# A change to a kernel

A Trainium2 kernel in raw Bass. Each change is traced through the code before it is run; then its result is given, and at the end why.

## The inputs

From the reference program:

~~~python
D_MODEL = 2048
BATCH = 1
SEQ = 256
DEPTH = 1
ML_HEADS = 8
ML_QK_DIM = D_MODEL // 2 // ML_HEADS
ML_V_DIM = D_MODEL // ML_HEADS
ML_QK_WIDTH = ML_HEADS * ML_QK_DIM
ML_WIDTH = ML_HEADS * ML_V_DIM
GATE_SOFTCAP = 15.0
DN_HEADS = 16
DN_HEAD_DIM = D_MODEL // DN_HEADS
DN_WIDTH = DN_HEADS * DN_HEAD_DIM
CONV_WIDTH = 4
CHUNK = 64
NORM_EPS = 1e-6
IN_SIZES = (ML_QK_WIDTH, ML_QK_WIDTH, ML_WIDTH, ML_WIDTH, ML_WIDTH, ML_HEADS, ML_HEADS,
            3 * DN_WIDTH, DN_WIDTH, DN_HEADS, DN_HEADS,
            D_MODEL, D_MODEL)
IN_DIM = sum(IN_SIZES)
OUT_DIM = ML_WIDTH + DN_WIDTH
GRID_W = 64
CTX_LEN = 256
MIX_WIDTH = D_MODEL
DA_HEADS = 8
DA_QK_DIM = 64
DA_V_DIM = 2 * DA_QK_DIM
DA_WIDTH = DA_HEADS * DA_V_DIM
NA_HEADS = 8
NA_HEAD_DIM = 128
NA_WIDTH = NA_HEADS * NA_HEAD_DIM
NA_WIN_ROWS = 8
NA_WIN_COLS = 16
Q_BLOCK = 128
ROPE_BASE = 10000.0
SUBLN_EPS = 1e-5
IN_COLS = 4 * DA_WIDTH + 4 * NA_WIDTH
NA_OFF = 4 * DA_WIDTH
_drawn_inputs = setup_inputs
def setup_inputs(seed=0):
    out = dict(first_inputs(seed))
    for name, value in second_inputs(seed + 1).items():
        if name != "x":
            out[name + "_2"] = value
    return out
def setup_inputs(seed=0):
    import zlib
    import numpy as np
    out = dict(_drawn_inputs(seed))
    spreads = {}
    factors = {'ml_i_bias': 8.0,
     'ml_norm_w': 8.0,
     'dn_norm_w': 4.661,
     'norm_g_2': 8.0,
     'b_mod_2': 4.325,
     'lam_q1_2': 64.0,
     'lam_k1_2': 64.0,
     'lam_q2_2': 6.157,
     'lam_k2_2': 5.509,
     'subln_g_2': 36.472,
     'rpb_2': 8.0,
     'final_g_2': 8.449}
    for name, (base, spread) in spreads.items():
        noise = np.random.default_rng([zlib.crc32(name.encode()), seed]).standard_normal(out[name].shape)
        drawn = base * np.exp(spread * noise) if base else spread * noise
        out[name] = __import__('jax').numpy.asarray(drawn.astype(out[name].dtype))
    for name, factor in factors.items():
        out[name] = (out[name] * factor).astype(out[name].dtype)
    return out
~~~

## The kernel

This version passes the check below. Parts that the changes do not touch are left out, as marked.

~~~python
from collections import namedtuple
from contextlib import ExitStack
import concourse.bass as bass
from concourse import mybir
F32 = mybir.dt.float32
F32R = mybir.dt.float32r
ALU = mybir.AluOpType
ACT = mybir.ActivationFunctionType
AX = mybir.AxisListType.X
T = 256
D = 2048
KT = D // 128
NEG = -1.0e30
KB = 1024
NW, MLW, NG, CV, CC, BM, DNW, SUB, CONV, VCOLS = 0, 16, 32, 48, 64, 80, 128, 129, 130, 322
# ... lines 16 to 27 left out
    for half in range(2):
# ... lines 29 to 32 left out
    for half in range(2):
# ... lines 34 to 59 left out
def end(kind, n):
    return LAST[NUMBER[kind, n]]
class Steps:
    def __init__(self, sem, steps):
        self.sem, self.place, self.count = sem, {s: i for i, s in enumerate(steps)}, 0
        assert len(self.place) == len(steps)
    def at(self, step, k=0):
        return self.sem, k * len(self.place) + self.place[step] + 1
    def inc(self, step, k=0):
        self.count += 1
        assert self.at(step, k)[1] == self.count, (step, k, self.count)
        return self.sem, 1
def timetable():
    plan = {s: [] for s in range(-1, NS)}
    def steps(stage, first, count, rate=1.0):
        for k in range(count):
# ... lines 76 to 87 stand in the diff
            steps("mod", 128 + 18 * g + 2 * i, 1)
        steps("mod", 128 + 18 * g + 17, 1)
    for half in range(2):
        steps(("ml", half), end("mlv", 2 * half + 1) + 1, 7)
# ... lines 92 to 113 left out
def hybrid_program(nc, A, out):
    with ExitStack() as ctx:
        def sb(name, shape, dt=F32):
            return ctx.enter_context(nc.sbuf_tensor(name, shape, dt))
# ... lines 118 to 131 left out
        def pad(n, k):
            return (n, [128, k * 256], F32)
        ident = sb("ident", [128, 128])
        ones = sb("ones", [128, 128])
        mask0 = sb("mask0", [128, 256])
        lmask = sb("lmask", [128, 7, 128])
        perm = sb("perm", [128, 128])
        cosT = sb("cosT", [128, 256])
# ... lines 140 to 148 stand in the diff
        colBe = sb("colBe", [128, 2, 16])
        colNB = sb("colNB", [128, 2, 16])
# ... lines 151 to 169 left out
        U = overlay(32 * KB,
# ... lines 171 to 175 left out
        R = overlay(80 * KB,
                    [("qk", [128, 8, T], F32), ("vv", [128, 4, T], F32),
                     ("yth", [128, 2, 4, T], F32),
                     ("E", [128, 4, 384], F32), ("PT", [128, 4, 384], F32), ("NT", [128, 4, 384], F32),
                     ("NM", [128, 2, 4, 128], F32), ("X", [128, 2, 4, 128], F32),
# ... lines 181 to 189 stand in the diff
                     ("yacc", [128, 2, D], F32)],
                    [("qT", [128, 8, T], F32), ("kT", [128, 8, T], F32), ("vml", [128, 2, D], F32),
                     ("hA", [128, 2, D], F32),
# ... lines 193 to 203 left out
        Z = overlay(16 * KB,
# ... lines 205 to 209 left out
                    [("fg", [128, D], F32), ("gmat", [128, 2, 128], F32)])
        uH, uL, hH, hL = U["uH"], U["uL"], R["hH"], R["hL"]
        oaH, oaL, obH, obL = (U[n] for n in ("oaH", "oaL", "obH", "obL"))
# ... lines 213 to 219 stand in the diff
        OA, qT2, kTaC, vaC, kTbC, vbC = (R[n] for n in ("OA", "qT2", "kTaC", "vaC", "kTbC", "vbC"))
        OB2, SGb, xhat = R["OB2"], R["SGb"], R["xhat"]
        hfin, res, growb = R["hfin"], R["res"], R["growb"]
        wmr, macc, cin, fw = (Z["wm0"], Z["wm1"]), Z["macc"], Z["cin"], Z["fw"]
        E1, E2, att, aT, bias = (Z[n] for n in ("E1", "E2", "att", "aT", "bias"))
        fg, gmat = Z["fg"], Z["gmat"]
        W1, U1, R2 = (E[:, :, 128 * i:128 * i + 128] for i in range(3))
        zth = yth[:, 0, :, :].rearrange("p (a b) t -> p a (b t)", a=2)
        ztmp = yth[:, 1, :, :].rearrange("p (a b) t -> p a (b t)", a=2)
# ... lines 229 to 234 stand in the diff
        out_rows = out.rearrange("b (t p) d -> p (b t) d", p=128)
        rpb = A["rpb_by_offset"]
        mul, add, sub, mx, mn = ALU.mult, ALU.add, ALU.subtract, ALU.max, ALU.min
        def f32(ap):
            return ap.bitcast(F32)
# ... lines 240 to 243 left out
        def half(bank, j):
            return bank[:, 256 * j:256 * j + 256]
        def sem(name):
            return ctx.enter_context(nc.semaphore(name))
        def steps(name, *names):
            return Steps(sem(name), names)
        x_in = [sem(f"x_in{n}") for n in range(4)]
        ident_in, vcol_in, rb_in, wsm_in = (sem(n + "_in") for n in ("ident", "vcol", "rb", "wsm"))
# ... lines 252 to 260 left out
        nx_act = steps("nx_act", "warm", "s0", "s1", "s2", "s3", "sqrt", "x1")
# ... lines 262 to 266 left out
        TU, THB, THA, TCTX, THX, TOA, TOB = 0, 8, 16, 24, 32, 40, 44
        def claim(e, bank, b, freed, *known):
            if bank[b] is not None and bank[b] not in known:
                e.wait_ge(*bank[b])
            bank[b] = freed
# ... lines 272 to 284 left out
        def turn_act(e, base, H, pairs, scale, shift, *free):
            for k in range(pairs):
# ... lines 287 to 290 left out
                for j in range(2):
                    c = 2 * k + j
                    a = e.activation(H[:, c, :], half(SB[k % 4], j), ACT.Identity, scale=scale(c),
                                     bias=shift(c) if shift else 0.0)
                a.then_inc(*tr_act.inc("h", base + k))
                yield
        def turn_dve(e, base, H, L, pairs, scale, shift):
            for k in range(pairs):
# ... lines 299 to 311 left out
                else:
                    for j, name in enumerate(("k", "l")):
                        c = 2 * k + j
# ... lines 315 to 435 stand in the diff
            e.tensor_scalar(colBe[:, :, :], colBe[:, :, :], 1.0, None, add).then_inc(*g_dve.inc("b1"))
            e.wait_ge(*g_dve.at("b1"))
# ... lines 438 to 490 stand in the diff
            e.reciprocal(o, o).then_inc(*says.inc("inv"))
            e.wait_ge(*says.at("inv"))
# ... lines 493 to 521 left out
            e.tensor_scalar(xin[:, 0, :], xin[:, 0, :], st[:, 4:5], None, mul).then_inc(*nx_dve.inc("x0"))
        cond_act = steps("cond_act", "e")
        cond_dve = steps("cond_dve", "a", "r", "s")
        def condition_act(e):
            e.activation(csil[:, :], vcol[:, CV:CV + 32], ACT.Exp, scale=-1.0).then_inc(*cond_act.inc("e"))
            yield
        def condition_dve(e):
# ... lines 529 to 532 left out
            e.reciprocal(csil[:, :], csil[:, :]).then_inc(*cond_dve.inc("r"))
            e.wait_ge(*cond_dve.at("r"))
            e.tensor_tensor(csil[:, :], csil[:, :], vcol[:, CV:CV + 32], mul).then_inc(*cond_dve.inc("s"))
            yield
# ... lines 537 to 556 stand in the diff
            n, kind = divmod(r, 3)
            banks = GB[2 * (r % 2):2 * (r % 2) + 2]
            y, th = yth[:, 0], yth[:, 1]
            e.wait_ge(*slot.at("mm", end("qkv", r)))
            if r == 0:
                e.wait_ge(*init.at("taps"))
            else:
                e.wait_ge(*cv_dve.at("dst", r - 1))
            for j in range(4):
                a = e.activation(y[:, j, :], half(banks[j // 2], j % 2), ACT.Identity,
                                 scale=col(CONV + 144 + 16 * kind + 4 * n + j), bias=0.0)
# ... lines 568 to 573 left out
            if kind < 2:
# ... lines 575 to 582 left out
                for b in range(2):
                    e.activation(sq[:, 2 * b:2 * b + 2, :], SB[2 + b][:, :], ACT.Ln,
                                 bias=eps[:, 0:1]).then_inc(*l2_act.inc(f"ln{b}", m))
# ... lines 586 to 649 left out
        def chain_turns():
# ... lines 651 to 671 stand in the diff
                if h == 0:
                    e.wait_ge(*l2_pool.at("n", 2 * n + 1))
                claim(e, bank, a, qd_dve.at(f"p{h}", n))
                claim(e, bank, a + 1, qd_dve.at(f"p{h}", n), qd_dve.at(f"p{h - 2}", n) if h >= 2 else None)
                e.matmul(SB[a][:, :], qk[:, 4 + h, 0:128], qk[:, h::4, :], start=True, stop=True, skip_group_check=True)
                e.matmul(SB[a + 1][:, 0:256], qk[:, 4 + h, 128:256], qk[:, h::4, 128:256], start=True, stop=True,
                         skip_group_check=True).then_inc(*qd_pe.inc(f"k{h}", n))
# ... lines 679 to 717 left out
            for h in range(4):
                m = e.matmul(SB[0][:, 128 * h:128 * h + 128], XT[:, 0, h, :], vt[:, 0, h, :], start=True, stop=True,
                             skip_group_check=True)
# ... lines 721 to 724 left out
            for h in range(4):
                m = e.matmul(SB[1][:, 128 * h:128 * h + 128], NT[:, h, 128:256], W1[:, h, :], start=True, stop=True,
                             skip_group_check=True)
# ... lines 728 to 731 left out
            for h in range(4):
                m = e.matmul(SB[2][:, 128 * h:128 * h + 128], XT[:, 1, h, :], R2[:, h, :], start=True, stop=True,
                             skip_group_check=True)
            m.then_inc(*qd_pe.inc("u", n))
            claim(e, bank, 3, qd_dve.at("o0", n))
            for h in range(4):
                m = e.matmul(SB[3][:, 128 * h:128 * h + 128], PT[:, h, 0:128], U1[:, h, :], start=True, stop=True,
                             skip_group_check=True)
            m.then_inc(*qd_pe.inc("o0", n))
            yield
            e.wait_ge(*qd_dve.at("U2", n))
            claim(e, bank, 0, qd_dve.at("o1", n))
            for h in range(4):
                o = SB[0][:, 128 * h:128 * h + 128]
                e.matmul(o, PT[:, h, 128:256], U1[:, h, :], start=True, stop=False, skip_group_check=True)
                m = e.matmul(o, PT[:, h, 256:384], U2[:, h, :], start=False, stop=True, skip_group_check=True)
# ... lines 748 to 759 stand in the diff
            for i in range(2):
                e.wait_ge(*qd_pe.at(f"x{i}", n))
                e.activation(X[:, i], SB[2 * i][:, :], ACT.Copy).then_inc(*qd_act.inc(f"x{i}", n))
            yield
            for turn in chain_turns():
                for i, s, l in turn:
                    b = 2 ** l
                    if s == "z" and i:
                        e.wait_ge(*qd_pe.at(f"z{l}1", n))
# ... lines 769 to 781 left out
            e.wait_ge(*qd_pe.at("o1", n))
# ... lines 783 to 789 left out
            e.activation(r, r, ACT.Ln, scale=1.0 / 128, bias=eps[:, 0:1]).then_inc(*qd_act.inc("ln", n))
            e.wait_ge(*qd_act.at("ln", n))
# ... lines 792 to 812 stand in the diff
                a, b = (SB[0], SB[1]) if h % 2 == 0 else (SB[2], SB[3])
                e.wait_ge(*qd_pe.at(f"k{h}", n))
                if h == 0:
                    e.wait_ge(*qd_act.at("E", n))
# ... lines 817 to 838 left out
            be = [colBe[:, i, 4 * n:4 * n + 4].unsqueeze(2).to_broadcast([128, 4, 128]) for i in range(2)]
# ... lines 840 to 842 left out
            e.wait_ge(*qd_pe.at("r", n))
            e.tensor_tensor(R2, four(SB[1]), vt[:, 1], add).then_inc(*qd_dve.inc("R", n))
            yield
            e.wait_ge(*qd_pe.at("u", n))
            e.tensor_tensor(U2[:, :, :], four(SB[2]), be[1], mul).then_inc(*qd_dve.inc("U2", n))
# ... lines 848 to 850 left out
            for i, b in ((0, 3), (1, 0)):
                e.tensor_tensor(OB[:, i, 512 * n:512 * n + 512].rearrange("p (h c) -> p h c", h=4), four(SB[b]),
# ... lines 853 to 858 stand in the diff
            e.wait_ge(*qd_dve.at("p3", n))
# ... lines 860 to 902 left out
        gb_act, yb_dve = steps("gb_act", "t0", "t1"), steps("yb_dve", "y0", "y1")
        def gate_b_act(e, n, banks):
            if n:
                e.wait_ge(*yb_dve.at("y1", n - 1))
            else:
                e.wait_ge(*tr_dve.at("l", THB + 7))
            for i in range(2):
                e.activation(thb[:, i, :], banks[i][:, :], ACT.Tanh, scale=0.5).then_inc(*gb_act.inc(f"t{i}", n))
        def out_b_dve(e, n, banks):
            e.wait_ge(*gb_act.at("t1", n))
            for i in range(2):
                e.scalar_tensor_tensor(out=yacc[:, i, 512 * n:512 * n + 512], in0=thb[:, i, :], scalar=1.0,
                                       in1=banks[i][:, :], op0=add, op1=mul).then_inc(*yb_dve.inc(f"y{i}", n))
# ... lines 916 to 922 stand in the diff
            if kind == "mlv":
                return vml[:, j, 512 * m:512 * m + 512]
            return (qT if kind == "mlq" else kT)[:, 4 * m + 2 * j:4 * m + 2 * j + 2, :]
        def ml_copy_act(e, kind, m, banks):
            e.activation(ml_to(kind, m, 0), banks[0][:, :], ACT.Copy).then_inc(*ml_act.inc("c", ML[kind, m]))
        def ml_copy_dve(e, kind, m, banks):
            e.tensor_copy(ml_to(kind, m, 1), banks[1][:, :]).then_inc(*ml_dve.inc("c", ML[kind, m]))
        def ml_pe(e, bank, hf):
            for k in range(5):
# ... lines 932 to 939 stand in the diff
                    v = [vml[:, i, 256 * h:256 * h + 256] for i in range(2)]
                    e.wait_ge(*mq_dve.at("p", h))
                    claim(e, bank, 2, mv_dve.at("d0", h))
                    claim(e, bank, 3, mv_dve.at("d1", h))
                    for o, l, r, a, b in ((SB[2][:, 0:256], p[:, 0:128], v[0], True, True),
# ... lines 945 to 949 left out
                        m = e.matmul(o, l, r, start=a, stop=b, skip_group_check=True)
                    m.then_inc(*mv_pe.inc("o", h))
# ... lines 952 to 963 stand in the diff
                if k:
                    h = 4 * hf + k - 1
# ... lines 966 to 969 left out
                if k < 4:
                    h = 4 * hf + k
                    e.wait_ge(*mq_dve.at("e", h))
                    e.activation(Em[:, h % 2, :], Em[:, h % 2, :], ACT.Exp).then_inc(*mq_act.inc("x", h))
# ... lines 974 to 978 left out
            e.activation(s, s, ACT.Exp, scale=-0.5).then_inc(*mn_act.inc("rs", hf))
            yield
        def mlstm_dve(e, hf):
            for k in range(5):
# ... lines 983 to 987 left out
                        e.tensor_copy(den[:, i, h:h + 1], SB[2 + i][:, 256:257]).then_inc(*mv_dve.inc(f"d{i}", h))
# ... lines 989 to 1004 stand in the diff
            a, b = 4 * hf, 4 * hf + 4
# ... lines 1006 to 1010 left out
            e.scalar_tensor_tensor(out=x, in0=d, scalar=-1.0, in1=d, op0=mul, op1=mx).then_inc(*mn_dve.inc("ab", hf))
            e.wait_ge(*mn_dve.at("ab", hf))
            e.tensor_tensor(x, x, colEn[:, :, a:b], mx).then_inc(*mn_dve.inc("mx", hf))
            e.wait_ge(*mn_dve.at("mx", hf))
# ... lines 1015 to 1305 left out
        KC = {(u.kind, u.n): k for k, u in enumerate(
# ... lines 1307 to 1836 left out
        def _(e):
# ... lines 1838 to 1843 left out
            stages = {"u": turn_dve(e, TU, uH, uL, 8, lambda c: col(NW + c), None), "gates": gates_dve(e),
# ... lines 1845 to 1856 left out
            for s in range(NS):
# ... lines 1858 to 1860 left out
                take_turns(stages, s)
# ... lines 1862 to 1875 stand in the diff
                if s == end("ga", 0):
                    gate_a_pool(e)
                if s == end("sb", 1):
# ... lines 1879 to 1881 left out
        def _(e):
            bank = [None] * 4
            e.wait_ge(ident_in, 16)
            stages = {"u": turn_pe(e, bank, TU, xin, 8, nx_dve.at("x0"), nx_act.at("x1")), "gates": gates_pe(e, bank),
# ... lines 1886 to 1900 left out
def _constants(np):
    f = np.float32
    ident = np.eye(128, dtype=f)
    s, t = np.arange(128)[:, None], np.arange(256)[None, :]
    mask0 = np.where(t < s, f(NEG), f(0)).astype(f)
# ... lines 1906 to 1925 left out
def kernel(**inputs):
# ... lines 1927 to 1934 left out
    arrays["c_vcol"] = np.ascontiguousarray(np.concatenate([
# ... lines 1936 to 1946 stand in the diff
    off = np.arange(64)[None, :] - np.arange(64)[:, None] + 15
    wide = np.pad(a["rpb_2"][0], ((0, 0), (0, 0), (48, 48)))
    arrays["rpb_by_offset"] = np.ascontiguousarray(wide[:, :, off + 48])
# ... lines 1950 to 1959 left out
~~~

## The check

Each version is built for the chip and then run in the instruction-level simulator with its race detector on. The run must end, and the outputs must be finite and agree with the reference within bounds. A version can fail by a data race, a semaphore race, a deadlock, NaN or inf, wrong values, a read of memory that it has not written, or a refusal by the build. The simulator fills memory that was never written with NaN and refuses most reads of bytes that still belong to an earlier tile.

## Change 1, to the kernel above

~~~diff
--- before.py
+++ after.py
@@ -76,12 +76,13 @@
             plan[first + int(k / rate)].append(stage)
     steps("u", -1, 3, 100)
     steps("u", 0, 5)
-    steps("gates", 5, 23, 1.0)
+    steps("gates", 5, 13, 1.0)
     steps("cond", 60, 2)
     for k in range(12):
         steps(("cv", k), end("qkv", k), 9 if k % 3 < 2 else 6)
     for n in range(4):
-        steps(("quad", n), end("qkv", 3 * n + 2) + 6, 27, 1.2)
+        steps(("quad", n), end("qkv", 3 * n + 2) + 6, 1)
+        steps(("quad", n), end("qkv", 3 * n + 2) + 7, 27, 1.2)
     steps("hb", end("dnz", 3) + 2, 8, 1.2)
     for g in range(12):
         for i in range(8):
@@ -140,9 +141,7 @@
         sinT = sb("sinT", [128, 256])
         nmask = sb("nmask", [128, 64])
         vcol = sb("vcol", [128, VCOLS])
-        rb = sb("rb", [16, 4])
-        rowG = sb("rowG", [16, 256])
-        rowM = sb("rowM", [8, 256])
+        rb = sb("rb", [128, 4])
         colA = sb("colA", [128, 2, 8])
         colEn = sb("colEn", [128, 2, 8])
         colG = sb("colG", [128, 2, 16])
@@ -181,9 +180,9 @@
                      ("XT", [128, 2, 4, 128], F32), ("Yp", [128, 2, 4, 128], F32),
                      ("vt", [128, 2, 4, 128], F32), ("U2", [128, 4, 128], F32),
                      ("sq", [128, 4, T], F32), ("OB", [128, 2, D], F32)],
-                    [pad("p8", 20), ("s_junk", [128, D], F32), ("wsm", [128, KT, 48], F32),
-                     ("wsH", [128, KT, 48], F32R), ("wsL", [128, KT, 48], F32R),
-                     ("gsm", [128, 2, 48], F32), ("rw", [16, 14, 256], F32)],
+                    [pad("p8", 20), ("wsm", [128, KT, 48], F32), ("wsH", [128, KT, 128], F32R),
+                     ("wsL", [128, KT, 128], F32R), ("rw", [128, 12, 256], F32)],
+                    [pad("p9", 31), ("s_junk", [128, D], F32)],
                     [pad("p1", 64), ("xin", [128, 2, D], F32)],
                     [("hH", [128, KT, T], F32R), ("hL", [128, KT, T], F32R), pad("p2", 16),
                      ("thb", [128, 2, 512], F32), ("tmp", [128, 2, 512], F32), pad("p3", 8),
@@ -213,7 +212,7 @@
         kTaX, vaX, kTbX, vbX = (U[n] for n in ("kTaX", "vaX", "kTbX", "vbX"))
         qk, vv, yth, E, PT, NT, NM = (R[n] for n in ("qk", "vv", "yth", "E", "PT", "NT", "NM"))
         X, XT, Yp, vt, U2, sq, OB = (R[n] for n in ("X", "XT", "Yp", "vt", "U2", "sq", "OB"))
-        s_junk, wsm, wsH, wsL, gsm, rw, xin = (R[n] for n in ("s_junk", "wsm", "wsH", "wsL", "gsm", "rw", "xin"))
+        s_junk, wsm, wsH, wsL, rw, xin = (R[n] for n in ("s_junk", "wsm", "wsH", "wsL", "rw", "xin"))
         thb, yacc = R["thb"], R["yacc"]
         qT, kT, vml, hA, mth, mtmp, Em, PTm = (R[n] for n in ("qT", "kT", "vml", "hA", "mth", "mtmp", "Em", "PTm"))
         hres, tha = R["hres"], R["tha"]
@@ -229,6 +228,8 @@
         GB = [ctx.enter_context(nc.psum_tensor(f"GB{i}", [128, 512], F32)) for i in range(4)]
         SB = [ctx.enter_context(nc.psum_tensor(f"SB{i}", [128, 512], F32)) for i in range(4)]
         h1d = nc.dram_tensor("h1_spill", [128, 2, D], F32).ap()
+        rowGd = nc.dram_tensor("decay_rows", [16, 256], F32).ap()
+        rowMd = nc.dram_tensor("maximum_rows", [8, 256], F32).ap()
         weights = {n: A[k].rearrange("a (kt p) c -> p (a kt) c", p=128) for n, k in (
             ("w_in", "w_in"), ("w_out", "w_out"), ("w_in2", "w_in_2"), ("w_out2", "w_out_2"), ("w_mod", "w_mod_2"))}
         x_rows = A["x"].rearrange("b (t p) d -> p (b t) d", p=128)
@@ -315,121 +316,95 @@
                         e.scalar_tensor_tensor(out=L[:, c, :], in0=half(SB[k % 4], j), scalar=scale(c),
                                                in1=f32(H[:, c, :]), op0=mul, op1=sub).then_inc(*tr_dve.inc(name, base + k))
                 yield
-        g_pe = steps("g_pe", "g", "t0", "t1", "t2", "tc")
-        g_act = steps("g_act", "wsH", "g0", "g1", "be", "ti", "tf", "me", "ml", "E", "de", "dl", "A")
-        g_dve = steps("g_dve", "wsL", "b1", "b2", "be", "rb", "ta", "ti", "tf",
-                      "ma", "mb", "mq", "mc", "ms", "mr", "mp", "mo", "f", "B", "A", "M", "rowM", "x",
-                      "da", "db", "dq", "dc", "ds", "dr", "dp", "do", "sp", "na", "g", "rowG",
-                      "colA", "colEn", "colG")
+        IG, FG, EG, BG, AG = slice(0, 8), slice(32, 40), slice(64, 72), slice(64, 80), slice(96, 112)
+        TT, SS, IP, YY, WW, CC_, LL, FF, BB, MM, QQ, GB_ = range(12)
+        zero = steps("zero", "H", "Q", "L")
+        g_pe = steps("g_pe", "g", "tb", "tc")
+        g_act = steps("g_act", "H0", "H1", "t", "gb", "ip", "be", "me", "ml", "A", "E")
+        g_dve = steps("g_dve", "L0", "L1", "rb", "s", "sa", "ma", "b1", "b2", "be", "mb", "mq", "mc", "ms", "mr", "mp", "mo",
+                      "f", "B", "sp", "na", "g", "rowG", "a", "M", "rowM", "x", "colA", "colEn", "colG")
+        rows_out = sem("rows_out")
+        def spread(ap, k):
+            return ap[:, :, 64 * k:64 * k + 64].rearrange("p t (g c) -> p t g c", g=2)[:, :, :, 0:8 + 8 * k]
+        def dense(ap, k):
+            return ap[:, :, 16 * k:16 + 32 * k].rearrange("p t (g c) -> p t g c", g=2)
         def gates_pe(e, bank):
             yield
-            e.wait_ge(*g_dve.at("wsL"))
+            e.wait_ge(*g_dve.at("L1"))
             e.wait_ge(*tr_dve.at("l", TU + 7))
-            for i in range(2):
-                claim(e, bank, i, g_act.at(f"g{i}"))
-                n = 0
-                for k in range(KT):
-                    for a, w in ((uH, wsH), (uL, wsH), (uH, wsL)):
-                        m = e.matmul(SB[i][:, 0:48], a[:, k, 128 * i:128 * i + 128], w[:, k, :],
-                                     start=n == 0, stop=n == 3 * KT - 1, skip_group_check=True)
-                        n += 1
+            claim(e, bank, 0, g_dve.at("sa"))
+            for k in range(KT):
+                for n, (a, w) in enumerate(((uH, wsH), (uL, wsH), (uH, wsL))):
+                    m = e.matmul(SB[0][:, 0:256], w[:, k, :], a[:, k, :], start=k == 0 and n == 0,
+                                 stop=k == KT - 1 and n == 2, skip_group_check=True)
             m.then_inc(*g_pe.inc("g"))
             yield
             yield
-            yield
-            e.wait_ge(*g_act.at("g1"))
-            for b, (c, n, freed) in enumerate(((0, 8, g_act.at("ti")), (8, 8, g_act.at("tf")), (32, 16, g_dve.at("ta")))):
-                claim(e, bank, b, freed, g_act.at("g0"), g_act.at("g1"))
-                for i in range(2):
-                    m = e.transpose(SB[b][0:n, 128 * i:128 * i + 128], gsm[:, i, c:c + n], ident[:, :])
-                m.then_inc(*g_pe.inc(f"t{b}"))
-            for _ in range(18):
-                yield
+            e.wait_ge(*g_act.at("gb"))
+            claim(e, bank, 1, g_act.at("be"))
+            for i in range(2):
+                m = e.transpose(SB[1][:, 16 * i:16 * i + 16], rw[BG, GB_, 128 * i:128 * i + 128], ident[BG, BG])
+            m.then_inc(*g_pe.inc("tb"))
+            for _ in range(9):
+                yield
+            e.wait_ge(*g_act.at("E"))
+            e.wait_ge(*zero.at("Q"))
             claim(e, bank, 3, g_dve.at("colG"))
-            e.wait_ge(*g_dve.at("rowG"))
-            e.wait_ge(*g_act.at("E"))
-            for i in range(2):
-                e.transpose(SB[3][:, 16 * i:16 * i + 8], rw[0:8, 9, 128 * i:128 * i + 128], ident[0:8, 0:8])
-                e.transpose(SB[3][:, 32 + 16 * i:40 + 16 * i], rw[0:8, 11, 128 * i:128 * i + 128], ident[0:8, 0:8])
-                m = e.transpose(SB[3][:, 64 + 16 * i:80 + 16 * i], rowG[:, 128 * i:128 * i + 128], ident[0:16, 0:16])
+            for i in range(2):
+                m = e.transpose(SB[3][:, 128 * i:128 * i + 128], rw[:, QQ, 128 * i:128 * i + 128], ident[:, :])
             m.then_inc(*g_pe.inc("tc"))
             yield
         def gates_act(e):
             e.wait_ge(wsm_in, 16)
-            e.activation(wsH[:, :, :], wsm[:, :, :], ACT.Copy).then_inc(*g_act.inc("wsH"))
-            yield
+            e.wait_ge(*zero.at("H"))
+            for k in range(2):
+                e.activation(spread(wsH, k), dense(wsm, k), ACT.Copy).then_inc(*g_act.inc(f"H{k}"))
+            yield
+            yield
+            e.wait_ge(*g_dve.at("rb"))
             e.wait_ge(*g_pe.at("g"))
-            for i in range(2):
-                e.activation(gsm[:, i, :], SB[i][:, 0:48], ACT.Copy).then_inc(*g_act.inc(f"g{i}"))
-            yield
-            yield
-            e.wait_ge(*g_act.at("g1"))
-            e.activation(colBe[:, :, :], gsm[:, :, 16:32], ACT.Exp, scale=-1.0).then_inc(*g_act.inc("be"))
-            yield
-            e.wait_ge(*g_dve.at("rb"))
-            e.wait_ge(*g_pe.at("t1"))
-            e.activation(rw[0:8, 0, :], SB[0][0:8, 0:256], ACT.Tanh, scale=1.0 / 15.0, bias=rb[0:8, 0:1]).then_inc(*g_act.inc("ti"))
-            e.activation(rw[0:8, 1, :], SB[1][0:8, 0:256], ACT.Tanh, scale=1.0 / 15.0, bias=rb[0:8, 1:2]).then_inc(*g_act.inc("tf"))
-            yield
-            yield
+            e.activation(rw[:, TT, :], SB[0][:, 0:256], ACT.Tanh, scale=1.0 / 15.0, bias=rb[:, 0:1]).then_inc(*g_act.inc("t"))
+            e.activation(rw[BG, GB_, :], SB[0][BG, 0:256], ACT.Copy).then_inc(*g_act.inc("gb"))
+            e.wait_ge(*g_act.at("t"))
+            e.activation(rw[FG, IP, :], rw[IG, TT, :], ACT.Copy, scale=15.0).then_inc(*g_act.inc("ip"))
+            yield
+            e.wait_ge(*g_pe.at("tb"))
+            e.activation(colBe[:, :, :], SB[1][:, 0:32].rearrange("p (i n) -> p i n", i=2), ACT.Exp,
+                         scale=-1.0).then_inc(*g_act.inc("be"))
             e.wait_ge(*g_dve.at("ma"))
-            e.activation(rw[0:8, 3, :], rw[0:8, 3, :], ACT.Exp, scale=-1.0).then_inc(*g_act.inc("me"))
+            e.activation(rw[:, YY, :], rw[:, YY, :], ACT.Exp, scale=-1.0).then_inc(*g_act.inc("me"))
+            yield
             yield
             yield
             e.wait_ge(*g_dve.at("mb"))
-            e.activation(rw[0:8, 5, :], rw[0:8, 4, :], ACT.Ln).then_inc(*g_act.inc("ml"))
+            e.activation(rw[:, CC_, :], rw[:, WW, :], ACT.Ln).then_inc(*g_act.inc("ml"))
+            e.activation(rb[:, 3:4], rb[:, 3:4], ACT.Exp).then_inc(*g_act.inc("A"))
+            yield
             yield
             yield
             yield
             e.wait_ge(*g_dve.at("x"))
-            e.activation(rw[0:8, 11, :], rw[0:8, 11, :], ACT.Exp, scale=-1.0).then_inc(*g_act.inc("E"))
-            yield
-            yield
-            yield
-            yield
-            e.wait_ge(*g_dve.at("da"))
-            e.activation(rw[:, 3, :], rw[:, 3, :], ACT.Exp, scale=-1.0).then_inc(*g_act.inc("de"))
-            yield
-            yield
-            e.wait_ge(*g_dve.at("db"))
-            e.activation(rw[:, 5, :], rw[:, 4, :], ACT.Ln).then_inc(*g_act.inc("dl"))
-            yield
+            e.wait_ge(*zero.at("Q"))
+            e.activation(rw[EG, QQ, :], rw[FG, BB, :], ACT.Exp, scale=-1.0).then_inc(*g_act.inc("E"))
+            yield
+        def gates_dve(e):
+            def r(k):
+                return rw[:, k, :]
+            e.wait_ge(*zero.at("L"))
+            for k in range(2):
+                e.wait_ge(*g_act.at(f"H{k}"))
+                e.tensor_tensor(spread(wsL, k), dense(wsm, k), f32(spread(wsH, k)), sub).then_inc(*g_dve.inc(f"L{k}"))
             e.wait_ge(rb_in, 16)
-            e.activation(rb[:, 3:4], rb[:, 3:4], ACT.Exp).then_inc(*g_act.inc("A"))
-            yield
-            yield
-            yield
-            yield
-        def log1p_dve(e, t, r, x, dst):
-            a, b, c = r(3), r(4), r(5)
-            e.scalar_tensor_tensor(out=a, in0=x, scalar=-1.0, in1=x, op0=mul, op1=mx).then_inc(*g_dve.inc(t + "a"))
-            yield
-            yield
-            e.wait_ge(*g_act.at(t + "e"))
-            e.tensor_scalar(b, a, 1.0, None, add).then_inc(*g_dve.inc(t + "b"))
-            yield
-            yield
-            e.wait_ge(*g_act.at(t + "l"))
-            e.tensor_scalar(dst, b, 1.0, None, ALU.is_equal).then_inc(*g_dve.inc(t + "q"))
-            e.wait_ge(*g_dve.at(t + "q"))
-            e.tensor_tensor(c, c, dst, add).then_inc(*g_dve.inc(t + "c"))
-            e.wait_ge(*g_dve.at(t + "c"))
-            e.scalar_tensor_tensor(out=dst, in0=b, scalar=-1.0, in1=dst, op0=add, op1=add).then_inc(*g_dve.inc(t + "s"))
-            e.wait_ge(*g_dve.at(t + "s"))
-            e.reciprocal(dst, dst).then_inc(*g_dve.inc(t + "r"))
-            yield
-            e.wait_ge(*g_dve.at(t + "r"))
-            e.tensor_tensor(c, c, dst, mul).then_inc(*g_dve.inc(t + "p"))
-            e.wait_ge(*g_dve.at(t + "p"))
-            e.tensor_tensor(dst, c, a, mul).then_inc(*g_dve.inc(t + "o"))
-        def gates_dve(e):
-            def r8(k):
-                return rw[0:8, k, :]
-            def r16(k):
-                return rw[:, k, :]
-            e.wait_ge(*g_act.at("wsH"))
-            e.tensor_tensor(wsL[:, :, :], wsm[:, :, :], f32(wsH[:, :, :]), sub).then_inc(*g_dve.inc("wsL"))
-            yield
+            e.tensor_scalar(rb[:, 0:1], rb[:, 0:1], 1.0 / 15.0, None, mul).then_inc(*g_dve.inc("rb"))
+            yield
+            yield
+            e.wait_ge(*g_act.at("t"))
+            e.tensor_scalar(r(SS), r(TT), 15.0, None, mul).then_inc(*g_dve.inc("s"))
+            e.wait_ge(*g_dve.at("s"))
+            e.wait_ge(*g_act.at("gb"))
+            e.tensor_scalar(rw[AG, SS, :], SB[0][AG, 0:256], rb[AG, 2:3], None, add).then_inc(*g_dve.inc("sa"))
+            e.wait_ge(*g_dve.at("sa"))
+            e.scalar_tensor_tensor(out=r(YY), in0=r(SS), scalar=-1.0, in1=r(SS), op0=mul, op1=mx).then_inc(*g_dve.inc("ma"))
             yield
             yield
             e.wait_ge(*g_act.at("be"))
@@ -438,53 +413,63 @@
             e.reciprocal(colBe[:, :, :], colBe[:, :, :]).then_inc(*g_dve.inc("b2"))
             e.wait_ge(*g_dve.at("b2"))
             e.tensor_scalar(colNB[:, :, :], colBe[:, :, :], -1.0, None, mul).then_inc(*g_dve.inc("be"))
-            yield
-            e.wait_ge(rb_in, 16)
-            e.tensor_scalar(rb[:, 0:2], rb[:, 0:2], 1.0 / 15.0, None, mul).then_inc(*g_dve.inc("rb"))
-            e.wait_ge(*g_pe.at("t2"))
-            e.tensor_scalar(r16(2), SB[2][0:16, 0:256], rb[:, 2:3], None, add).then_inc(*g_dve.inc("ta"))
-            e.wait_ge(*g_act.at("ti"))
-            e.tensor_scalar(r8(0), r8(0), 15.0, None, mul).then_inc(*g_dve.inc("ti"))
-            e.wait_ge(*g_act.at("tf"))
-            e.tensor_scalar(r8(1), r8(1), 15.0, None, mul).then_inc(*g_dve.inc("tf"))
-            yield
-            e.wait_ge(*g_dve.at("tf"))
-            yield from log1p_dve(e, "m", r8, r8(1), r8(6))
+            e.wait_ge(*g_act.at("me"))
+            e.tensor_scalar(r(WW), r(YY), 1.0, None, add).then_inc(*g_dve.inc("mb"))
+            yield
+            yield
+            e.wait_ge(*g_act.at("ml"))
+            e.tensor_scalar(r(LL), r(WW), 1.0, None, ALU.is_equal).then_inc(*g_dve.inc("mq"))
+            e.wait_ge(*g_dve.at("mq"))
+            e.tensor_tensor(r(CC_), r(CC_), r(LL), add).then_inc(*g_dve.inc("mc"))
+            e.wait_ge(*g_dve.at("mc"))
+            e.scalar_tensor_tensor(out=r(LL), in0=r(WW), scalar=-1.0, in1=r(LL), op0=add, op1=add).then_inc(*g_dve.inc("ms"))
+            e.wait_ge(*g_dve.at("ms"))
+            e.reciprocal(r(LL), r(LL)).then_inc(*g_dve.inc("mr"))
+            yield
+            e.wait_ge(*g_dve.at("mr"))
+            e.tensor_tensor(r(CC_), r(CC_), r(LL), mul).then_inc(*g_dve.inc("mp"))
+            e.wait_ge(*g_dve.at("mp"))
+            e.tensor_tensor(r(LL), r(CC_), r(YY), mul).then_inc(*g_dve.inc("mo"))
+            yield
             e.wait_ge(*g_dve.at("mo"))
-            e.scalar_tensor_tensor(out=r8(7), in0=r8(1), scalar=0.0, in1=r8(6), op0=mn, op1=sub).then_inc(*g_dve.inc("f"))
+            e.scalar_tensor_tensor(out=rw[FG, FF, :], in0=rw[FG, SS, :], scalar=0.0, in1=rw[FG, LL, :], op0=mn,
+                                   op1=sub).then_inc(*g_dve.inc("f"))
             e.wait_ge(*g_dve.at("f"))
-            e.tensor_tensor_scan(out=r8(8), data0=r8(7), data1=r8(7), initial=0.0, op0=add,
+            e.tensor_tensor_scan(out=rw[FG, BB, :], data0=rw[FG, FF, :], data1=rw[FG, FF, :], initial=0.0, op0=add,
                                  op1=ALU.bypass).then_inc(*g_dve.inc("B"))
-            yield
-            e.wait_ge(*g_dve.at("B"))
-            e.tensor_tensor(r8(9), r8(0), r8(8), sub).then_inc(*g_dve.inc("A"))
-            e.wait_ge(*g_dve.at("A"))
-            e.tensor_tensor_scan(out=r8(10), data0=r8(9), data1=r8(9), initial=0.0, op0=mx,
-                                 op1=ALU.bypass).then_inc(*g_dve.inc("M"))
-            e.wait_ge(*g_dve.at("M"))
-            e.tensor_scalar(rowM[:, :], r8(10), -1.0, None, mul).then_inc(*g_dve.inc("rowM"))
-            e.tensor_tensor(r8(11), r8(8), r8(10), add).then_inc(*g_dve.inc("x"))
-            yield
-            yield
-            yield
-            yield from log1p_dve(e, "d", r16, r16(2), r16(12))
-            e.wait_ge(*g_dve.at("do"))
-            e.scalar_tensor_tensor(out=r16(12), in0=r16(2), scalar=0.0, in1=r16(12), op0=mx, op1=add).then_inc(*g_dve.inc("sp"))
+            e.scalar_tensor_tensor(out=rw[AG, FF, :], in0=rw[AG, SS, :], scalar=0.0, in1=rw[AG, LL, :], op0=mx,
+                                   op1=add).then_inc(*g_dve.inc("sp"))
             e.wait_ge(*g_act.at("A"))
             e.tensor_scalar(rb[:, 3:4], rb[:, 3:4], -1.0, None, mul).then_inc(*g_dve.inc("na"))
             e.wait_ge(*g_dve.at("na"))
-            e.tensor_scalar(r16(12), r16(12), rb[:, 3:4], None, mul).then_inc(*g_dve.inc("g"))
+            e.tensor_scalar(rw[AG, FF, :], rw[AG, FF, :], rb[AG, 3:4], None, mul).then_inc(*g_dve.inc("g"))
+            yield
             e.wait_ge(*g_dve.at("g"))
-            e.tensor_tensor_scan(out=rowG[:, :], data0=r16(12), data1=r16(12), initial=0.0, op0=add,
+            e.wait_ge(*zero.at("Q"))
+            e.tensor_tensor_scan(out=rw[AG, QQ, :], data0=rw[AG, FF, :], data1=rw[AG, FF, :], initial=0.0, op0=add,
                                  op1=ALU.bypass).then_inc(*g_dve.inc("rowG"))
-            yield
+            e.wait_ge(*g_act.at("ip"))
+            e.tensor_tensor(rw[FG, QQ, :], rw[FG, IP, :], rw[FG, BB, :], sub).then_inc(*g_dve.inc("a"))
+            e.wait_ge(*g_dve.at("a"))
+            e.tensor_tensor_scan(out=rw[FG, MM, :], data0=rw[FG, QQ, :], data1=rw[FG, QQ, :], initial=0.0, op0=mx,
+                                 op1=ALU.bypass).then_inc(*g_dve.inc("M"))
+            e.wait_ge(*g_dve.at("M"))
+            e.tensor_scalar(rw[FG, IP, :], rw[FG, MM, :], -1.0, None, mul).then_inc(*g_dve.inc("rowM"))
+            e.tensor_tensor(rw[FG, BB, :], rw[FG, BB, :], rw[FG, MM, :], add).then_inc(*g_dve.inc("x"))
             yield
             yield
             e.wait_ge(*g_pe.at("tc"))
-            s3 = SB[3][:, 0:96].rearrange("p (a i n) -> p a i n", a=3, i=2)
-            e.tensor_copy(colA[:, :, :], s3[:, 0, :, 0:8]).then_inc(*g_dve.inc("colA"))
-            e.tensor_copy(colEn[:, :, :], s3[:, 1, :, 0:8]).then_inc(*g_dve.inc("colEn"))
-            e.tensor_copy(colG[:, :, :], s3[:, 2, :, :]).then_inc(*g_dve.inc("colG"))
+            s3 = SB[3][:, 0:256].rearrange("p (i n) -> p i n", i=2)
+            e.tensor_copy(colA[:, :, :], s3[:, :, FG]).then_inc(*g_dve.inc("colA"))
+            e.tensor_copy(colEn[:, :, :], s3[:, :, EG]).then_inc(*g_dve.inc("colEn"))
+            e.tensor_copy(colG[:, :, :], s3[:, :, AG]).then_inc(*g_dve.inc("colG"))
+            yield
+        def gates_pool(e):
+            for _ in range(10):
+                yield
+            e.wait_ge(*g_dve.at("rowM"))
+            e.dma_start(rowGd, rw[AG, QQ, :]).then_inc(rows_out, 16)
+            e.dma_start(rowMd, rw[FG, IP, :]).then_inc(rows_out, 16)
             yield
         def newton_dve(e, says, o, v, w, root):
             e.wait_ge(*root)
@@ -537,20 +522,21 @@
         cv_act = steps("cv_act", "y", "t")
         cv_dve = steps("cv_dve", *[f"{j}{sh}" for j in range(4) for sh in (1, 2, 3)], "dst")
         l2_pe, l2_act, l2_pool = steps("l2_pe", "s"), steps("l2_act", "sq", "ln0", "ln1", "ex"), steps("l2_pool", "n")
-        qd_pe = steps("qd_pe", "tv0", "tv1", "rg0", "rg1", "k0", "k1", "k2", "k3", "x0", "x1",
+        qd_pe = steps("qd_pe", "tv0", "tv1", "k0", "k1", "k2", "k3", "x0", "x1",
                       *[f"{'yzt'[k % 3]}{k // 3 + 1}{i}" for m in range(18) for i, k in ((0, m), (1, m - 1)) if 0 <= k < 17],
                       "w", "r", "u", "o0", "o1")
         qd_act = steps("qd_act", "vt0", "vt1", "E", "x0", "x1",
                        *[f"{'yzt'[k % 3]}{k // 3 + 1}{i}" for m in range(18) for i, k in ((0, m), (1, m - 1))
                          if 0 <= k < 17 and (k % 3 == 2 or (k % 3 == 1 and i == 1))],
                        "W", "q", "ln", "rs")
-        qd_dve = steps("qd_dve", "e1", "e3", "p0", "p1", "p2", "p3",
+        qd_dve = steps("qd_dve", "ea", "eb", "p0", "p1", "p2", "p3",
                        *[f"{'yzt'[k % 3]}{k // 3 + 1}{i}" for m in range(18) for i, k in ((0, m), (1, m - 1))
                          if 0 <= k < 17 and (k % 3 == 0 or (k % 3 == 1 and i == 0))],
                        "U", "R", "U2", "o0", "o1")
         qd_pool = steps("qd_pool", "m0", "a0", "m1", "a1", "n10", "n11",
                         *[f"{s}{k // 3 + (1 if s == 'f' else 2)}{i}" for m in range(18) for i, k in ((0, m), (1, m - 1))
                           if 0 <= k < 17 and k % 3 == 0 for s in ("fn" if k < 15 else "f")])
+        rowG_in, rowM_in = sem("rowG_in"), sem("rowM_in")
         def taken(kind, n):
             return vv[:, :, :] if kind == 2 else qk[:, 4 * kind:4 * kind + 4, :]
         def conv_act(e, r):
@@ -651,21 +637,13 @@
             for m in range(18):
                 yield [(i, "yzt"[k % 3], k // 3 + 1) for i, k in ((0, m), (1, m - 1)) if 0 <= k < 17]
         def quad_pe(e, bank, n):
+            yield
             e.wait_ge(*cv_dve.at("dst", 3 * n + 2))
             for i in range(2):
                 claim(e, bank, i, qd_act.at(f"vt{i}", n))
                 for h in range(4):
                     m = e.transpose(SB[i][:, 128 * h:128 * h + 128], vv[:, h, 128 * i:128 * i + 128], ident[:, :])
                 m.then_inc(*qd_pe.inc(f"tv{i}", n))
-            if n == 0:
-                e.wait_ge(*g_dve.at("rowG"))
-            for b in range(2):
-                claim(e, bank, 2 + b, qd_dve.at(f"e{2 * b + 1}", n))
-                for j in range(2):
-                    h = 4 * n + 2 * b + j
-                    m = e.matmul(half(SB[2 + b], j), ident[0:16, h:h + 1].to_broadcast([16, 128]), rowG[:, :],
-                                 start=True, stop=True, skip_group_check=True)
-                m.then_inc(*qd_pe.inc(f"rg{b}", n))
             yield
             for h in range(4):
                 a = 0 if h % 2 == 0 else 2
@@ -748,12 +726,13 @@
             m.then_inc(*qd_pe.inc("o1", n))
             yield
         def quad_act(e, n):
+            yield
             for i in range(2):
                 e.wait_ge(*qd_pe.at(f"tv{i}", n))
                 if i == 0 and n:
                     e.wait_ge(*qd_dve.at("R", n - 1))
                 e.activation(vt[:, i], SB[i][:, :], ACT.Copy).then_inc(*qd_act.inc(f"vt{i}", n))
-            e.wait_ge(*qd_dve.at("e3", n))
+            e.wait_ge(*qd_dve.at("eb", n))
             e.activation(E[:, :, :], E[:, :, :], ACT.Exp).then_inc(*qd_act.inc("E", n))
             for _ in range(4):
                 yield
@@ -792,21 +771,20 @@
             e.activation(r, r, ACT.Exp, scale=-0.5).then_inc(*qd_act.inc("rs", n))
             yield
         def quad_dve(e, n):
+            yield
             if n == 0:
                 e.wait_ge(*g_dve.at("colG"))
                 e.wait_ge(mask_in, 16)
-            else:
-                e.wait_ge(*qd_dve.at("o1", n - 1))
-            for b in range(2):
-                e.wait_ge(*qd_pe.at(f"rg{b}", n))
-                for j in range(2):
-                    h = 2 * b + j
-                    g0, g1 = (colG[:, i, 4 * n + h:4 * n + h + 1] for i in range(2))
-                    s = half(SB[2 + b], j)
-                    e.scalar_tensor_tensor(out=E[:, h, 0:256], in0=s, scalar=g0, in1=mask0[:, :], op0=sub, op1=add)
-                    v = e.scalar_tensor_tensor(out=E[:, h, 256:384], in0=s[:, 128:256], scalar=g1,
-                                               in1=mask0[:, 0:128], op0=sub, op1=add)
-                v.then_inc(*qd_dve.inc(f"e{2 * b + 1}", n))
+            e.wait_ge(rowG_in, 16 * (n + 1))
+            for h in range(4):
+                v = e.scalar_tensor_tensor(out=E[:, h, 256:384], in0=E[:, h, 128:256],
+                                           scalar=colG[:, 1, 4 * n + h:4 * n + h + 1], in1=mask0[:, 0:128], op0=sub, op1=add)
+            v.then_inc(*qd_dve.inc("ea", n))
+            e.wait_ge(*qd_dve.at("ea", n))
+            for h in range(4):
+                v = e.scalar_tensor_tensor(out=E[:, h, 0:256], in0=E[:, h, 0:256],
+                                           scalar=colG[:, 0, 4 * n + h:4 * n + h + 1], in1=mask0[:, :], op0=sub, op1=add)
+            v.then_inc(*qd_dve.inc("eb", n))
             yield
             sc = 128.0 ** -0.5
             for h in range(4):
@@ -853,6 +831,13 @@
                                 r[:, i, :].unsqueeze(2).to_broadcast([128, 4, 128]), mul).then_inc(*qd_dve.inc(f"o{i}", n))
             yield
         def quad_pool(e, n):
+            if n == 0:
+                e.wait_ge(rows_out, 32)
+                e.wait_ge(*g_dve.at("colG"))
+            else:
+                e.wait_ge(*qd_dve.at("o1", n - 1))
+            e.dma_start(E[:, :, 0:256], rowGd[4 * n:4 * n + 4, :].partition_broadcast(128)).then_inc(rowG_in, 16)
+            yield
             yield
             yield
             yield
@@ -916,7 +901,7 @@
         ml_act, ml_dve = steps("ml_act", "c"), steps("ml_dve", "c")
         ML = {(kind, m): k for k, (kind, m) in enumerate(
             (u.kind, u.n) for u in UNITS if u.kind in ("mlq", "mlk", "mlv"))}
-        mq_pe, mq_act, mq_dve = steps("mq_pe", "s"), steps("mq_act", "x"), steps("mq_dve", "e", "p")
+        mq_pe, mq_act, mq_dve = steps("mq_pe", "s"), steps("mq_act", "x"), steps("mq_dve", "ea", "e", "p")
         mv_pe, mv_act, mv_dve = steps("mv_pe", "o"), steps("mv_act", "q0", "q1"), steps("mv_dve", "d0", "d1")
         mn_act, mn_dve = steps("mn_act", "ln", "rs"), steps("mn_dve", "ab", "mx", "inv", "s1", "s2", "x", "h0", "h1")
         def ml_to(kind, m, j):
@@ -932,8 +917,6 @@
                 if k == 0:
                     e.wait_ge(*ml_act.at("c", 4 * hf + 3))
                     e.wait_ge(*ml_dve.at("c", 4 * hf + 3))
-                    if hf == 0:
-                        e.wait_ge(*g_dve.at("rowM"))
                 if k:
                     h = 4 * hf + k - 1
                     p = PTm[:, h % 2]
@@ -952,12 +935,18 @@
                 if k < 4:
                     h = 4 * hf + k
                     claim(e, bank, 0, mq_dve.at("p", h), mq_dve.at("p", h - 1) if k else None)
-                    claim(e, bank, 1, mq_dve.at("e", h))
                     e.matmul(SB[0][:, 0:256], kT[:, h, 0:128], qT[:, h, :], start=True, stop=True, skip_group_check=True)
                     e.matmul(SB[0][:, 256:384], kT[:, h, 128:256], qT[:, h, 128:256], start=True, stop=True,
-                             skip_group_check=True)
-                    e.matmul(SB[1][:, 0:256], ident[0:8, h:h + 1].to_broadcast([8, 128]), rowM[:, :], start=True,
-                             stop=True, skip_group_check=True).then_inc(*mq_pe.inc("s", h))
+                             skip_group_check=True).then_inc(*mq_pe.inc("s", h))
+                yield
+        def mlstm_pool(e, hf):
+            for k in range(4):
+                h = 4 * hf + k
+                if h >= 2:
+                    e.wait_ge(*mq_dve.at("p", h - 2))
+                else:
+                    e.wait_ge(*yb_dve.at("y1", 3))
+                e.dma_start(Em[:, h % 2, 0:256], rowMd[h:h + 1, :].partition_broadcast(128)).then_inc(rowM_in, 16)
                 yield
         def mlstm_act(e, hf):
             for k in range(5):
@@ -989,16 +978,16 @@
                 if k < 4:
                     h = 4 * hf + k
                     m = Em[:, h % 2]
-                    if h >= 2:
-                        e.wait_ge(*mq_dve.at("p", h - 2))
-                    e.wait_ge(*mq_pe.at("s", h))
-                    e.scalar_tensor_tensor(out=m[:, 0:256], in0=SB[1][:, 0:256], scalar=colA[:, 0, h:h + 1],
-                                           in1=mask0[:, :], op0=add, op1=add)
-                    e.scalar_tensor_tensor(out=m[:, 256:384], in0=SB[1][:, 128:256], scalar=colA[:, 1, h:h + 1],
-                                           in1=mask0[:, 0:128], op0=add, op1=add).then_inc(*mq_dve.inc("e", h))
+                    e.wait_ge(rowM_in, 16 * (h + 1))
+                    e.scalar_tensor_tensor(out=m[:, 256:384], in0=m[:, 128:256], scalar=colA[:, 1, h:h + 1],
+                                           in1=mask0[:, 0:128], op0=add, op1=add).then_inc(*mq_dve.inc("ea", h))
+                    e.wait_ge(*mq_dve.at("ea", h))
+                    e.scalar_tensor_tensor(out=m[:, 0:256], in0=m[:, 0:256], scalar=colA[:, 0, h:h + 1],
+                                           in1=mask0[:, :], op0=add, op1=add).then_inc(*mq_dve.inc("e", h))
                     if h >= 2:
                         e.wait_ge(*mv_dve.at("d1", h - 2))
                     e.wait_ge(*mq_act.at("x", h))
+                    e.wait_ge(*mq_pe.at("s", h))
                     e.scalar_tensor_tensor(out=PTm[:, h % 2, :], in0=SB[0][:, 0:384], scalar=128.0 ** -0.5, in1=m,
                                            op0=mul, op1=mul).then_inc(*mq_dve.inc("p", h))
                 yield
@@ -1862,14 +1851,20 @@
             last_dve(e)
         @block.gpsimd
         def _(e):
+            e.memset(wsH[:, :, :], 0.0).then_inc(*zero.inc("H"))
+            e.memset(rw[:, QQ, :], 0.0).then_inc(*zero.inc("Q"))
             for dst, name, done in ((mask0[:, :], "c_mask0", mask_in), (lmask[:, :, :], "c_lmask", lmask_in),
                                     (perm[:, :], "c_perm", perm_in), (cosT[:, :], "c_cos", cos_in),
                                     (sinT[:, :], "c_sin", sin_in), (nmask[:, :], "c_nmask", nmask_in),
                                     (lamr[:, :, :], "c_lam", lam_in)):
                 e.dma_start(dst, A[name]).then_inc(done, 16)
+            e.wait_ge(*nx_act.at("s3"))
+            e.memset(wsL[:, :, :], 0.0).then_inc(*zero.inc("L"))
             stages = {"mod": modulate_pool(e), "ctx": context_pool(e), "h1": h1_spill_pool(e), "attb": attend_b_pool(e),
                       "ob": gated_b_pool(e)}
+            stages["gates"] = gates_pool(e)
             stages.update({("cv", r): conv_pool(e, r) for r in range(12)})
+            stages.update({("ml", hf): mlstm_pool(e, hf) for hf in range(2)})
             stages.update({("quad", n): quad_pool(e, n) for n in range(4)})
             take_turns(stages, -1)
             for s in range(NS):
@@ -1936,11 +1931,11 @@
         cols(a["norm_w"], 16), cols(a["ml_norm_w"], 16), cols(a["norm_g_2"], 16), cols(a["c_2"], 16),
         cols(a["c_ctx_2"], 16), cols(a["b_mod_2"], 48), cols(a["dn_norm_w"], 1), cols(a["subln_g_2"], 1),
         cols(a["dn_conv_w"], 192)], axis=1))
-    rb = np.zeros((16, 4), np.float32)
+    rb = np.zeros((128, 4), np.float32)
     rb[0:8, 0] = a["ml_i_bias"][0]
-    rb[0:8, 1] = a["ml_f_bias"][0]
-    rb[:, 2] = a["dn_dt_bias"][0]
-    rb[:, 3] = a["dn_a_log"][0]
+    rb[32:40, 0] = a["ml_f_bias"][0]
+    rb[96:112, 2] = a["dn_dt_bias"][0]
+    rb[96:112, 3] = a["dn_a_log"][0]
     arrays["c_rb"] = rb
     arrays["c_lam"] = np.ascontiguousarray(
         np.stack([a[n][0] for n in ("lam_q1_2", "lam_k1_2", "lam_q2_2", "lam_k2_2")])[None])
~~~

### Trace

1. Hunks in order.
 - Timetable: `gates` goes from 23 turns to 13; each `quad` gets one turn at +6, then 27 from +7.
 - Buffers: `rb` becomes [128, 4]; `rowG`, `rowM` and `gsm` go. `wsH`/`wsL` widen to 128 columns, `rw` becomes [128, 12, 256], `s_junk` moves.
 - DRAM: `rowGd`, `rowMd` are new.
 - Gates: rewritten on row groups 0, 32, 64, 96, with banks SB[0], SB[1], SB[3] and semaphores `zero`, `g_*`, `rows_out`; `gates_pool` is new.
 - Quad: the broadcast matmuls into SB[2], SB[3] become a DMA into `E` on `rowG_in`; steps `ea`, `eb`.
 - mLSTM: the broadcast matmul into SB[1] becomes `mlstm_pool` DMAs into `Em` on `rowM_in`; step `ea` is added.
 - GpSimd block: three memsets and new stages. Host: `c_rb` is laid out by the new groups.

2. Layout in R. `wsm` is 16·48·4 = 3 KiB at 20–23, `wsH` 8 KiB at 23–31, `wsL` 31–39, `rw` 12 KiB at 39–51. `s_junk` sits at 31–39, on top of `wsL`. Can the zero of `wsL` meet the norm's scratch? `e.wait_ge(*nx_act.at("s3"))` stands before that memset, and the s-steps are the square sums, so those two writes are ordered. `xin` starts at 64, clear of `rw`.

3. Weight spreading. `dense(wsm, 0)` is columns 0:16 as 2×8, going to 0:8 and 32:40; `dense(wsm, 1)` is 16:48 as 2×16, going to 64:80 and 96:112. These are `IG`, `FG`, `BG`, `AG`. The gaps come from the memsets, waited on by `zero.at("H")` and `zero.at("L")`. So the product fills all 128 partitions of SB[0] with finite numbers. `rb` is zero outside its groups, so every row of the shared log1p chain is defined.

4. Gate order. The incs run L0, L1, rb, s, sa, ma, b1, b2, be, mb, mq, mc, ms, mr, mp, mo, f, B, sp, na, g, rowG, a, M, rowM, x, colA, colEn, colG, as declared. ACT runs H0, H1, t, gb, ip, be, me, ml, A, E, also as declared. ACT and DVE both read SB[0]: DVE's `sa` waits `gb`, and the third ACT operation reads SBUF only, so no bank conflict arises. SBUF operand pairs share a start quadrant, e.g. `rw[FG, IP, :]` with `rw[FG, BB, :]`. `rowM` overwrites `IP` after waiting `M`, which is past `a`. `QQ` is zeroed before groups 32, 64 and 96 fill it, so the full transpose reads defined bytes. This closes.

5. Turns. Gates turn T0 is slot 5. DVE: T0 L and rb, T2 t to ma, T4 be and mb, T6 ml to mr, T7 mo, T8 f to g, T9 rowG to x, T11 `tc`. ACT: T2 t, T3 be and me, T6 ml, T10 E. PE: T1 g, T3 tb, then nine yields give `tc` at T12. DVE in slot 16 therefore waits on a PE instruction of slot 17. Does PE need something DVE issues later in slot 16 to get there? The relevant PE loop and claims of GB, and the bodies of the convolution stages, are left out. A stall is visible; a cycle is not shown.

6. The rows in DRAM. Pool waits `rowM`, whose count is above `rowG` and `a`, then starts two DMAs, each +16 on `rows_out`. The only printed wait is `e.wait_ge(rows_out, 32)`, the full total, so either completion order serves. Later reads of `rowMd` follow that wait on the same queue.

7. `E` and `rowG_in`. For n = 0 Pool waits `rows_out` 32 and `colG`; `E` at 20–26 KiB covers `wsm` and part of `wsH`, both finished by then. DMA n = 1 waits `qd_dve.at("o1", 0)`, and DVE passes `rowG_in` 16 well before o1 of quad 0. For n = 3, DMA 3 starts after o1 of quad 2, past the wait for 48. One DMA is in flight at a time, and `o1` also retires W1, U1 and R2, the slices of `E`. The in-place pair reads 128:256 in `ea`, and `eb` waits `ea` before overwriting it. This closes.

8. `Em` and `rowM_in`. First trips: for h = 0 Pool waits `yb_dve.at("y1", 3)` and issues into `Em[:, 0]`; for h = 1 the branch is the same wait, already met, and it issues into `Em[:, 1]`. Does anything make DMA 1 wait for DMA 0? Between them stands only `yield`; the printed code has no wait on `rowM_in` by Pool, nor on any step that follows DMA 0. Both are in flight on one semaphore.

9. DVE for h = 0: `e.wait_ge(rowM_in, 16 * (h + 1))`, so 16. The Trainium skill, in its DMA page on the increment of 16, says a DMA's count arrives as separate increments from engines that finish independently, and that with two DMAs in flight on one semaphore such a wait can pass before the first has landed. Eight from DMA 0 and eight from DMA 1 meet 16. Then `ea` reads `m[:, 128:256]` with part of the row still missing.

10. Middle and last trips. h = 2: Pool waits `mq_dve.at("p", 0)`, which says DMA 0 landed only if the wait for 16 was sound, and says nothing of DMA 1. DVE's wait for 32 follows p of head 0, so DMA 1 and DMA 2 can both feed it. h = 7: DMA 7 waits p of head 5, so DMA 6 may still be running when the wait for 112 is made. The pattern repeats for most heads, but not for the last, whose wait for 128 takes the full total. Contrast step 7, where the previous wait always precedes the next issue.

11. Could the shared Pool queue supply order? The same page says that DMAs on one queue are not ordered in completion, and that one semaphore per in-flight slot is needed. The two halves of `Em` are two slots with one semaphore.

12. Rest of mLSTM. Each `Em` half is rewritten after p of head h−2, its last reader. `PTm` still waits `mq_pe` s for SB[0]. The removed SB[1] claim goes with its matmul. `rowMd[h:h+1, :].partition_broadcast(128)` may carry a unit dimension against [128, 256]; how the builder treats that is not printed.

13. Ranking. The gate rewrite holds on the printed lines. The turn offset of step 5 and the unit dimension of step 12 are only possible faults. The shared `rowM_in` is shown by printed waits on every schedule: the wait for 16 can be met by increments of DMA 0 and DMA 1 together. The expected failure is a semaphore race at the first mLSTM head, with the stale read of `Em` as its consequence.

Verdict before the run: it fails with a semaphore race (chance of passing: 15 in 100).

### Result

The version was refused by the build.

~~~text
AssertionError: memset: ap has dtype dt.float32r, which MEMSET cannot write (the compiler back end fails NEFF generation with NCC_IXCG864, an ISA check); memset a float32 bitcast of the access pattern instead, ap.bitcast(dt.float32), which fills it with the constant's float32 bits (a float32r matmul truncates the low 12 mantissa bits of whatever the tile holds)
  line 1952, in kernel: hybrid_program(nc, args, out)
  line 1852, in hybrid_program: @block.gpsimd
  line 1854, in _: e.memset(wsH[:, :, :], 0.0).then_inc(*zero.inc("H"))
~~~

## Trying a fix

The message refuses `e.memset(wsH[:, :, :], 0.0)`, at line 1854 of the failing version, because the access pattern has dtype float32r, which MEMSET cannot write. The overlay `R` declares `wsH` and `wsL` as `[128, KT, 128]` with `F32R`. Change 1 widened both from 48 columns and added GpSimd memsets to fill the gaps between the spread groups. The second one, `e.memset(wsL[:, :, :], 0.0)`, has the same dtype and is not reached by this build. The memset of `rw[:, QQ, :]` is F32 and needs nothing. A repair has to zero the same bytes through a float32 view while the matmuls keep their float32r operands. The kernel's `f32(ap)` returns `ap.bitcast(F32)`, so wrapping both destinations suffices; redeclaring the buffers as F32 would change the matmul operands.

~~~diff
--- before.py
+++ after.py
@@ -1852,5 +1852,5 @@
         @block.gpsimd
         def _(e):
-            e.memset(wsH[:, :, :], 0.0).then_inc(*zero.inc("H"))
+            e.memset(f32(wsH[:, :, :]), 0.0).then_inc(*zero.inc("H"))
             e.memset(rw[:, QQ, :], 0.0).then_inc(*zero.inc("Q"))
             for dst, name, done in ((mask0[:, :], "c_mask0", mask_in), (lmask[:, :, :], "c_lmask", lmask_in),
@@ -1860,5 +1860,5 @@
                 e.dma_start(dst, A[name]).then_inc(done, 16)
             e.wait_ge(*nx_act.at("s3"))
-            e.memset(wsL[:, :, :], 0.0).then_inc(*zero.inc("L"))
+            e.memset(f32(wsL[:, :, :]), 0.0).then_inc(*zero.inc("L"))
             stages = {"mod": modulate_pool(e), "ctx": context_pool(e), "h1": h1_spill_pool(e), "attb": attend_b_pool(e),
                       "ob": gated_b_pool(e)}
~~~

Both memsets now write float32 zeros over the same bytes, and zero has the same bits in either type, so this refusal should go. Counts and space stay as they were. The refusal stopped the build before anything ran, so a second fault may show: the DMAs for heads 0 and 1 share `rowM_in` without a wait between them, and the wait for 16 can be met by a mixture. That makes a full pass unlikely. Chance of passing: 14 in 100.

The patched version failed with a semaphore race.

~~~text
SemaphoreRace: DVE (I-5829) waits for semaphore $163 rowM_in >= 16, which can be met by Pool (I-8356) (incremented it to 16) and also by Pool (I-8358) (incremented it to 32): on hardware the wait may pass after either.
~~~

### A second try, on top of the first

The run shows that the first fault is gone: both memsets build, and another fault that the refusal hid now shows. The message says that the DVE wait for `rowM_in` at 16 can be met by the Pool DMA that brings it to 16 and also by the one that brings it to 32. In `mlstm_pool`, heads 0 and 1 both wait only for `yb_dve.at("y1", 3)`, so their DMAs are in flight together, each adding 16 to one semaphore in partial increments. DMA 1 follows neither the wait of head 0 nor the completion of DMA 0. Later heads wait p of head h-2, and most of them overlap likewise. A repair has to give each half of `Em` its own semaphore. Waiting for DMA h-1 before issuing DMA h would also order them, but would give up the overlap of the two halves.

~~~diff
--- before.py
+++ after.py
@@ -537,5 +537,5 @@
                         *[f"{s}{k // 3 + (1 if s == 'f' else 2)}{i}" for m in range(18) for i, k in ((0, m), (1, m - 1))
                           if 0 <= k < 17 and k % 3 == 0 for s in ("fn" if k < 15 else "f")])
-        rowG_in, rowM_in = sem("rowG_in"), sem("rowM_in")
+        rowG_in, rowM_in = sem("rowG_in"), [sem(f"rowM_in{i}") for i in range(2)]
         def taken(kind, n):
             return vv[:, :, :] if kind == 2 else qk[:, 4 * kind:4 * kind + 4, :]
@@ -947,5 +947,5 @@
                 else:
                     e.wait_ge(*yb_dve.at("y1", 3))
-                e.dma_start(Em[:, h % 2, 0:256], rowMd[h:h + 1, :].partition_broadcast(128)).then_inc(rowM_in, 16)
+                e.dma_start(Em[:, h % 2, 0:256], rowMd[h:h + 1, :].partition_broadcast(128)).then_inc(rowM_in[h % 2], 16)
                 yield
         def mlstm_act(e, hf):
@@ -979,5 +979,5 @@
                     h = 4 * hf + k
                     m = Em[:, h % 2]
-                    e.wait_ge(rowM_in, 16 * (h + 1))
+                    e.wait_ge(rowM_in[h % 2], 16 * (h // 2 + 1))
                     e.scalar_tensor_tensor(out=m[:, 256:384], in0=m[:, 128:256], scalar=colA[:, 1, h:h + 1],
                                            in1=mask0[:, 0:128], op0=add, op1=add).then_inc(*mq_dve.inc("ea", h))
~~~

Each semaphore now carries four DMAs, ending at 64, and DVE waits for 16, 32, 48 and 64 on it. DMA h is issued after p of head h-2, which DVE reaches only past the wait for DMA h-2, so no uncounted increment can meet a wait early. The change takes one more semaphore; the message's number 163 leaves likely room below 256. A fault elsewhere, in left-out stages or in values, stays possible, but the traced order closes. Chance of passing: 77 in 100.

The patched version passed the check.

The run confirms that both faults are gone for the check: the float32 views build, and two `rowM_in` semaphores cure the race while the DMAs into the two halves of `Em` may still overlap. The patched version was not run on a chip. Nothing of the change is given up. The second try's "has to give each half of `Em` its own semaphore" is too strong, since its next sentence names another order that would serve. The first try's "has to zero the same bytes through a float32 view" is too strong as well: an instruction that may write float32r, such as the `ACT.Copy` that writes `wsH`, could copy zeros into the gaps.

## Why change 1 failed

The rule that decides the refusal comes from the message: MEMSET cannot write a float32r access pattern, since an ISA check of the compiler back end fails it. Before the change `wsH` and `wsL` had 48 columns and no gaps. An `ACT.Copy` and a `tensor_tensor` wrote them whole, and no memset touched them. Through `f32(...)` the same bytes receive zero as a legal float32 write, so the gap columns hold zero for the matmul.

The runs showed a second fault, whose rule is the semaphore's. Where each DMA adds 16, an increment that a `wait_ge` did not count is safe only when it is ordered after the wait, or after the increments that the wait counted. The DMA of head 1 was ordered after neither. Before the change no DMA carried this row: a matmul broadcast `rowM` from SBUF into SB[1], and DVE waited for `mq_pe` s.

On a chip. The build refuses this version, so no program exists and nothing reaches a chip.

The trace in hindsight. Step 3 went wrong. It said "The gaps come from the memsets, waited on by `zero.at("H")` and `zero.at("L")`", testing order only and assuming that a memset may write any dtype. The declarations `("wsH", [128, KT, 128], F32R)` and `("wsL", [128, KT, 128], F32R)` are printed. The same diff wraps the view for a VectorE read, `f32(spread(wsH, k))`, while the new memsets go without. No step tested the new memsets' operands for legality.

Step 13 ranked a race first, though a refusal comes before any run. Its sentence "The gate rewrite holds on the printed lines" is false too, since the refused memset of `wsH` is part of that rewrite.

Steps 8 to 11 held: once the memsets built, the shared `rowM_in` failed at the wait for 16, as step 9 foretold. The two possible faults that step 13 names, the turn offset of step 5 and the unit dimension of step 12, stay in the patched version, which passed: the offset caused no deadlock there, and `partition_broadcast(128)` was accepted.

To carry over. When a change adds a memset, look up the declared dtype of the tile it writes: a float32r view is refused, and a float32 bitcast of it serves. Check operand legality of each new instruction before ranking races.
